# A change to a kernel

A Trainium2 kernel in Tile. Each change is traced through the code before it is run; then its result is given, and at the end why.

## The inputs

From the reference program:

~~~python
D_MODEL = 1024
BATCH = 1
SEQ = 512
DEPTH = 1
D_MIX = D_MODEL
ATTN_WIDTH = D_MIX // 2
HEAD_DIM = 64
N_HEADS = ATTN_WIDTH // HEAD_DIM
CONV_WIDTH = D_MIX - ATTN_WIDTH
CONV_GROUPS = CONV_WIDTH // HEAD_DIM
CONV_K = 31
D_IN = 3 * ATTN_WIDTH + N_HEADS + 2 * CONV_WIDTH
D_FF = int(math.ceil((8 * D_MODEL / 3) / 256) * 256)
Q_BLOCK = 128
N_MOD = 6
EPS = 1e-6
DEPTH_2 = 2
N_A_LAYERS = DEPTH_2 // 2
N_B_LAYERS = DEPTH_2 - N_A_LAYERS
M_EXPAND = 2
M_D_INNER = M_EXPAND * D_MODEL
M_HEADDIM = 64
M_HEADS = M_D_INNER // M_HEADDIM
M_GROUPS = 4
M_D_STATE = 128
M_D_CONV = 4
M_CHUNK = 128
M_CONV_DIM = M_D_INNER + 2 * M_GROUPS * M_D_STATE
M_IN_DIM = 2 * M_D_INNER + 2 * M_GROUPS * M_D_STATE + M_HEADS
SB_HEAD_DIM = 64
SB_HEADS = D_MODEL // SB_HEAD_DIM
SB_WIDTH = SB_HEADS * SB_HEAD_DIM
SB_BLOCK = 128
_drawn_inputs = setup_inputs
def setup_inputs(seed=0):
    out = dict(first_inputs(seed))
    for name, value in second_inputs(seed + 1).items():
        if name != "x":
            out[name + "_2"] = value
    return out
def setup_inputs(seed=0):
    import zlib
    import numpy as np
    out = dict(_drawn_inputs(seed))
    spreads = {}
    factors = {'conv_b': 8.0,
     'conv_ln_g': 3.706,
     'conv_ln_b': 8.0,
     'mix_pre_g': 2.847,
     'mix_post_g': 3.576,
     'ffn_pre_g': 2.721,
     'ffn_post_g': 4.053,
     'ada_b': 3.491,
     'ada_b_2': 4.789,
     'norm_g_2': 2.669,
     'm_conv_b_2': 8.0,
     'm_d_2': 11.914,
     'm_norm_g_2': 4.145,
     'kv_ada_b_2': 8.0,
     'kv_norm_g_2': 8.0}
    for name, (base, spread) in spreads.items():
        noise = np.random.default_rng([zlib.crc32(name.encode()), seed]).standard_normal(out[name].shape)
        drawn = base * np.exp(spread * noise) if base else spread * noise
        out[name] = __import__('jax').numpy.asarray(drawn.astype(out[name].dtype))
    for name, factor in factors.items():
        out[name] = (out[name] * factor).astype(out[name].dtype)
    return out
~~~

## The kernel

This version passes the check below. Parts that the changes do not touch are left out, as marked.

~~~python
from contextlib import ExitStack, nullcontext
from itertools import zip_longest
import concourse.bass as bass
import concourse.tile as tile
from concourse import mybir
from concourse._compat import with_exitstack
F32 = mybir.dt.float32
F32R = mybir.dt.float32r
I32 = mybir.dt.int32
BF16 = mybir.dt.bfloat16
AF = mybir.ActivationFunctionType
ALU = mybir.AluOpType
AX = mybir.AxisListType
P = 128
S = 512
D = 1024
NT = S // P
KD = D // P
EPS = 1e-6
NEG = -1.0e30
NRAW = 4
NRING = 4
# ... lines 23 to 32 stand in the diff
    "ffn.fin": 0, "ffn.load": 25, "ffn.osplit": -770, "ffn.split": -820, "ffn.sum": -370, "fin": 400, "fox.ba":
    220, "fox.bb": 0, "fox.bc": 410, "fox.bd": -400, "fox.be": 25, "fox.bf": 70, "fox.bl": -400, "fox.bn": 400,
    "fox.bp": 0, "fox.br": 10, "fox.colsum": 50, "fox.evac": 25, "fox.evac_t": -110, "fox.fin": 90, "fox.load":
    -200, "fox.osplit": 400, "fox.split": 0, "fox.tap": 25, "gate": -180, "keys": -860, "ln": 35, "load": 170,
    "mamba.ba": -230, "mamba.bb": -60, "mamba.bc": 40, "mamba.bd": 200, "mamba.be": 100, "mamba.bf": -400,
    "mamba.bl": -200, "mamba.bn": 0, "mamba.bp": 0, "mamba.br": 0, "mamba.colsum": 65, "mamba.evac": 160,
    "mamba.evac_t": -25, "mamba.fin": -50, "mamba.load": -360, "mamba.osplit": -100, "mamba.split": 25,
    "mamba.sum": -410, "mod": -55, "norm": 50, "off": -10, "osplit": -100, "rows": 200, "sb.evac": 400, "sb.fin":
    -90, "sb.load": 0, "sb.osplit": 50, "sb.split": -410, "sb.sum": 5, "sb_attend": -10, "scores_last": 350,
# ... lines 42 to 48 stand in the diff
            "l2 f3 p3 l3")
class Unit:
    def __init__(self, w, k0, nk, c0, nc, big=False, whole=False):
        self.src = w[k0 * P : (k0 + nk) * P, c0 : c0 + nc].rearrange("(k p) c -> p k c", p=P)
        self.nk, self.nc, self.big, self.whole = nk, nc, big, whole
        self.parts = None
# ... lines 55 to 58 left out
class Out:
    def __init__(self, b, w, ktiles, acts, big=()):
        self.b, self.acts, self.ktiles = b, acts, ktiles
        self.units = [b.add(Unit(w, k, 1, 0, D, big=i in big)) for i, k in enumerate(ktiles)]
        self.n = len(ktiles)
        self.nsplit, self.sp, self.pss, self.next = 0, {}, {}, [0] * NT
    def split(self, i):
        nc = self.b.nc
        if i // 2 not in self.sp:
            self.sp[i // 2] = self.b.big(F32R)
# ... lines 69 to 72 left out
    def steps(self, ts, ks, ahead=0):
        def step(t, hf, i):
            b = self.b
            if t not in self.pss:
                self.pss[t] = [b.psum("pa" if t < 2 else "ps") for _ in range(2)]
            while self.nsplit <= i:
                with b.prio("osplit"):
                    self.split(self.nsplit)
            wh, wl = b.take(self.units[i])
            if self.nsplit <= min(ks[-1] + ahead, self.n - 1):
                with b.prio("osplit"):
                    self.split(self.nsplit)
            sp, j = self.sp[i // 2], i % 2
            tb, cs = slice(t * P, (t + 1) * P), slice(hf * 512, hf * 512 + 512)
            b.mm3(self.pss[t][hf], sp[:, j, tb], sp[:, 2 + j, tb], wh[:, 0, cs], wl[:, 0, cs], i == 0, i == self.n - 1)
            if t == NT - 1 and hf == 1:
                b.drop(self.units[i])
        for t in ts:
            self.next[t] = ks[-1] + 1
        return [lambda t=t, hf=hf, i=i: step(t, hf, i) for t in ts for hf in (0, 1) for i in ks]
    def last(self, t):
        return self.steps([t], range(self.next[t], self.n))
    def rest(self, i0):
        steps = []
        for i in range(i0, self.n - 4, 2):
            steps += self.steps(range(NT), (i, i + 1), 2)
        return steps + self.steps((0, 1), (self.n - 4, self.n - 3), 2)
class Body:
    def __init__(self, ctx, tc, A, out):
        self.tc, self.nc, self.A, self.out = tc, tc.nc, A, out
        pool = lambda name, bufs, **kw: ctx.enter_context(tc.tile_pool(name=name, bufs=bufs, **kw))
        self.cp = pool("cp", 1)
# ... lines 105 to 107 left out
        self.bp = pool("bp", 2)
# ... lines 109 to 112 left out
        self.ps = pool("ps", 4, space=bass.MemoryType.PSUM)
        self.dram = pool("dram", 1, space=bass.MemoryType.DRAM)
# ... lines 115 to 118 left out
        self.nload = self.nsplit = self.nraw = self.ring = 0
        self.mods = {}
        self.delayed, self.late = [], []
        self.summing = False
    def instructions(self):
        return list(self.nc.cur_bb.bb.instructions)
# ... lines 125 to 130 stand in the diff
            e = str(i.engine)
            if e in prev:
                self.order(i, prev[e])
            prev[e] = i
    def behind(self, n, m):
        ins = self.instructions()
        last = {str(i.engine): i for i in ins[:m]}
        for i in ins[n:]:
            if str(i.engine) in last:
                self.order(i, last[str(i.engine)])
    def run(self, *lists):
        order = [((i + 0.5) / len(l), n, f) for n, l in enumerate(lists) for i, f in enumerate(l)]
        for _, _, f in sorted(order, key=lambda o: o[:2]):
            f()
            self.pump()
    def prio(self, name):
        n = PRIO.get(self.stage + "." + name, PRIO.get(name, 0))
        return self.tc.high_priority(n) if n else nullcontext()
    def at(self, name, steps):
        def f(step):
            with self.prio(name):
                step()
        return [lambda step=step: f(step) for step in steps]
    def urgent(self, f):
        with self.prio("chain"):
            f()
    def side(self, *lists):
        for z in zip_longest(*lists):
# ... lines 159 to 164 left out
    def psum(self, tag="ps"):
        return self.ps.tile([P, 512], F32, tag=tag, name=self.nm(tag))
    def w512(self, dt=F32):
        return self.wk.tile([P, 512], dt, tag="w512", name=self.nm("w"))
    def big(self, dt=F32):
        return self.lp.tile([P, 4, 512], dt, tag="big", name=self.nm("b"))
# ... lines 171 to 173 left out
    def add(self, u):
        self.plan.append(u)
# ... lines 176 to 180 left out
    def load(self, upto=None):
        while self.nload < (len(self.plan) if upto is None else upto) and self.nraw < NRAW:
# ... lines 183 to 185 left out
            with self.prio("load"):
                self.nc.sync.dma_start(u.raw.rearrange("p (k c) -> p k c", k=u.nk), u.src)
            u.at = self.clock
            self.nload += 1
            self.nraw += 1
    def split(self, u):
# ... lines 192 to 200 left out
        if u.big:
            b = self.big(F32R).rearrange("p a b -> p (a b)")
# ... lines 203 to 257 left out
        mm(ps, lhsT=lh, rhs=rh, start=first, stop=False)
        mm(ps, lhsT=lh, rhs=rl, start=False, stop=False)
        mm(ps, lhsT=ll, rhs=rh, start=False, stop=last)
    def proj_f(self, w, c0, ncol, act, evac):
        steps = []
        for u0 in range(0, ncol, 256):
# ... lines 264 to 266 left out
            for j0 in range(0, un, P):
                box = []
                def step(k, j0=j0, m=min(P, un - j0), kk=kk, un=un, u0=u0, units=units, box=box):
                    if k == 0:
                        box.append(self.psum("pa"))
# ... lines 272 to 277 left out
                    if k == KD - 1:
                        with self.prio("evac"):
                            evac((u0 + j0) // P, box[0])
                steps += [lambda k=k, f=step: f(k) for k in range(KD)]
        return steps
    def proj_32(self, w, c0, act, bias, evac):
# ... lines 284 to 286 left out
        def step(k0):
            if k0 == 0:
                box.append(self.psum("pa"))
# ... lines 290 to 298 left out
        def out():
            x = self.w512()
            nc.scalar.activation(x, box[0], AF.Identity, bias=bias())
            ps = self.psum()
            for c in range(NT):
                nc.tensor.transpose(ps[:, c * P : (c + 1) * P], x[:, c * P : (c + 1) * P], self.ident)
            evac(ps.rearrange("p (c k n) -> p c n k", c=NT, k=4))
        return [lambda: step(0), lambda: step(4)], out
    def proj_t(self, w, c0, act, evac, first=False):
        units = [self.add(Unit(w, k0, 2, c0, 512, big=first and k0 < 4)) for k0 in range(0, KD, 2)]
        pss = {}
        def step(t, k):
            if k == 0:
                pss[t] = self.psum("pa")
# ... lines 313 to 319 left out
            if k == KD - 1:
                if first:
                    self.late.append(lambda: evac(t, pss[t]))
                else:
                    with self.prio("evac_t"):
                        evac(t, pss[t])
# ... lines 326 to 328 left out
    def consts(self):
        nc, cp = self.nc, self.cp
        t = lambda sh, dt, n: cp.tile(sh, dt, name=n, tag=n)
        self.ident = t([P, P], F32, "ident")
        nc.gpsimd.memset(self.ident, 1.0)
        nc.gpsimd.affine_select(out=self.ident, in_=self.ident, pattern=[[-1, P]], base=0, channel_multiplier=1,
                                compare_op=ALU.is_equal, fill=0.0)
        self.identb = t([P, P], BF16, "identb")
        nc.vector.tensor_copy(self.identb, self.ident)
        self.own = t([P, S], BF16, "own")
        nc.vector.memset(self.own[:, : S - P], 0.0)
        nc.vector.tensor_copy(self.own[:, S - P :], self.ident)
# ... lines 341 to 343 left out
        nc.vector.memset(zf, 0.0)
        mf = self.w512()[:, :P]
        nc.gpsimd.affine_select(out=mf, in_=zf, pattern=[[-1, P]], base=0, channel_multiplier=1,
                                compare_op=ALU.is_ge, fill=NEG)
        self.mask_le = t([P, P], BF16, "mask_le")
        nc.vector.tensor_copy(self.mask_le, mf)
# ... lines 350 to 355 stand in the diff
        for b in (0, 32):
            nc.gpsimd.affine_select(out=e[b : b + 32, :], in_=e[b : b + 32, :], pattern=[[-1, 32]], base=0,
                                    channel_multiplier=1, compare_op=ALU.is_equal, fill=0.0)
        self.E = t([P, 32], F32R, "E")
        nc.vector.tensor_copy(self.E, e)
    def rows_to_cols(self, rows, name):
        nc = self.nc
        n = sum(r.shape[0] for r in rows)
        st = self.w512()
        o = 0
        for r in rows:
            nc.sync.dma_start(st[o : o + r.shape[0], 0:P], r)
            o += r.shape[0]
        c = self.cp.tile([P, n], F32, name=name, tag=name)
        def f(ps=None):
            ps = self.psum() if ps is None else ps
            nc.tensor.transpose(ps[:, :n], st[:n, 0:P], self.ident[:n, :n])
            nc.vector.tensor_copy(c, ps[:, :n])
        return c, f
    def bcast_row(self, row):
        t = self.bp.tile([P, D], F32, tag="bc", name=self.nm("bc"))
        self.nc.sync.dma_start(t, row.partition_broadcast(P))
        return t
    def colsum(self, out, parts):
# ... lines 380 to 383 left out
    def ada_sums(self, w, c0, c, fin):
        nc = self.nc
        box = {}
        def step(k):
            def f(raw):
                if k == 0:
                    self.summing = True
                    box["a"] = self.bp.tile([P, D], F32, tag="bc", name=self.nm("acc"))
                acc, ck = box["a"], c[:, k : k + 1]
                if k == 0:
                    nc.vector.tensor_scalar(acc, raw, ck, None, ALU.mult)
                else:
                    nc.vector.scalar_tensor_tensor(acc, raw, ck, acc, ALU.mult, ALU.add)
                if k == KD - 1:
                    self.after(16, lambda: fin(acc))
            return f
        return [Sums(w, k, c0, step(k)) for k in range(KD)]
    def ada_cols(self, w, c0, c, bias, gain, name):
        nc = self.nc
        def fin(acc):
            ps = self.psum()
            with self.prio("colsum"):
                for j in range(KD):
                    self.colsum(ps[:, j : j + 1], [acc[:, j * P : (j + 1) * P]])
            g = self.cp.tile([P, KD], F32, name=name, tag=name)
            b = self.v[bias]
# ... lines 410 to 416 left out
        return self.ada_sums(w, c0, c, fin)
    def ada_row(self, w, c0, brow, grow, c, name):
        nc = self.nc
        def fin(acc):
# ... lines 421 to 425 left out
            def bias():
                for hf in range(2):
                    hs = slice(hf * 512, hf * 512 + 512)
                    nc.vector.tensor_tensor(acc[0:1, hs], acc[0:1, hs], b[hf][0:1, :], ALU.add)
            def row():
                ps, s = self.psum()[:, :256], self.w512()[:, :256]
                with self.prio("colsum"):
                    for j in range(4):
                        nc.tensor.matmul(ps[32 * j : 32 * j + 32, :], lhsT=self.ones[:, 0:32],
                                         rhs=acc[:, j * 256 : j * 256 + 256], start=True, stop=True)
# ... lines 436 to 450 left out
        self.nc.scalar.activation(junk, src, AF.Square, scale=scale, accum_out=dst)
# ... lines 452 to 462 left out
    def rsqrt(self, m, new):
        nc = self.nc
        i, y, u, mh = new(), new(), new(), new()
        steps = [
# ... lines 467 to 477 left out
        ps = self.psum()
# ... lines 479 to 525 left out
        def f():
            G, Sh = (self.mods[n] for n in mod)
            y = [v.rearrange("p (k c) -> p k c", k=4) for v in xn]
            for k in range(4):
                for i in range(2):
                    g, s = G[:, 4 * i + k : 4 * i + k + 1], Sh[:, 4 * i + k : 4 * i + k + 1]
                    if i == 0:
                        nc.vector.tensor_scalar(y[i][:, k, :], pt[i][:, k, :], g, s, ALU.mult, ALU.add)
                    else:
                        nc.scalar.activation(y[i][:, k, :], pt[i][:, k, :], AF.Identity, scale=g, bias=s)
                if k == 3:
                    for i in range(2):
                        hi, lo = h()[0][i][:, :, tb], h()[1][i][:, :, tb]
                        nc.scalar.copy(hi, y[i])
                        nc.gpsimd.tensor_tensor(lo, y[i], hi.bitcast(F32), ALU.subtract)
            if keep is not None:
                for i in range(2):
                    (nc.scalar.copy, nc.vector.tensor_copy)[i](keep()[i][:, :, tb], pt[i])
# ... lines 544 to 570 left out
        nc.scalar.activation(e, e, AF.Exp, scale=-1.0)
# ... lines 572 to 581 left out
    def stack(self, hi, lo, src, r, scale=None):
# ... lines 583 to 598 left out
    def qk(self, ps, qs, ks, kx, t, mask, extra=None):
# ... lines 600 to 611 left out
    def pv(self, Ps, v, c0, done, tag="pa"):
        nc = self.nc
        box, pts = {}, {}
        def trans(s, e):
            if s == 0 and e == 0:
                box["po"] = self.psum(tag)
            N = S - s * P
            ps = self.psum()
            for t in range(s, NT):
                nc.tensor.transpose(ps[:, (t - s) * P : (t - s + 1) * P], Ps()[e][t][:, s * P : (s + 1) * P], self.ident)
            pts[s, e] = self.w512()
            (nc.scalar.copy, nc.vector.tensor_copy)[e](pts[s, e][:, :N], ps[:, :N])
        def mms(s):
            for e in (0, 1):
                c = c0 + 64 * e
                nc.tensor.matmul(box["po"][64 * e : 64 * e + 64, s * P :], lhsT=v[:, s, c : c + 64],
                                 rhs=pts[s, e][:, : S - s * P], start=s == 0, stop=s == NT - 1)
        steps = []
        for i in range(8 + LAG):
            def f(i=i):
                if i < 8:
                    trans(i // 2, i % 2)
                if i >= LAG and (i - LAG) % 2:
                    mms((i - LAG) // 2)
            steps.append(f)
        return steps + [lambda: done(box["po"])]
    def fox(self):
        nc, A = self.nc, self.A
        w = A["w_in"][0]
        act = lambda: self.h
        h = self.h = self.new_h()
        got = {}
        keep = lambda n: lambda j, ps: got.__setitem__(n, ps)
        cu = []
        for k in range(KD):
            cu.append(self.add(Unit(w, k, 1, 1544 + P, 7 * P)))
        c3 = self.proj_f(w, 1544, P, act, keep("val"))
        self.sums = (self.ada_cols(A["ada_w"][0], 4 * D, self.c1, "bG2", "gG2", "G2")
                     + self.ada_cols(A["ada_w"][0], 3 * D, self.c1, "bS2", None, "S2")
                     + self.ada_row(A["ada_w"][0], 2 * D, A["ada_b"][:, 2 * D : 3 * D], A["mix_post_g"], self.c1, "g1"))
        v = []
        pv = self.proj_t(w, 1024, act, lambda t, ps: nc.scalar.copy(v[0][:, t, :], ps))
        lf = []
        def ef(ps):
# ... lines 656 to 660 left out
            lf.append(f)
        pf, f1 = self.proj_32(w, 1536, act, lambda: self.b_f, ef)
        X, Y, Q = [], [], []
        for i in range(4):
            def eq(j, ps):
                X.append(self.big(F32R))
                if not Y:
                    Y.append(self.big(F32R))
# ... lines 669 to 672 left out
                    self.stack_k(X[-1][:, 2 + e, :], Y[0][:, 2 * (i % 2) + e, :], ps, e)
            self.rate = RATE[i]
            Q.append((self.proj_f(w, i * P, P, act, eq), self.proj_f(w, 512 + i * P, P, act, ek)))
        self.rate = 1
        y, at = [], []
        out = Out(self, A["w_o"][0], list(range(8)),
# ... lines 679 to 714 stand in the diff
        for k in range(KD):
# ... lines 716 to 722 stand in the diff
            if k == 1:
                self.ada_raw(KD - 1)
            hk, lk = h[0][k // 4][:, k % 4, :], h[1][k // 4][:, k % 4, :]
            prods = [(j, a, b) for a, b in ((wh, hk), (wl, hk), (wh, lk)) for j in (0, 4, 1, 5, 2, 6, 3)]
            if k + 2 < KD:
                self.first_sums(k + 2, 0)
            for i, (j, a, b) in enumerate(prods):
# ... lines 730 to 736 left out
                nc.tensor.matmul(acc[j], lhsT=a[:, 0, j * P : j * P + P], rhs=b, start=k == 0 and i < 7,
                                 stop=k == KD - 1 and i >= 14)
                if k == KD - 1 and i >= 14 and j in (3, 4, 5, 6):
                    sg = sigmoid(acc[j])
                    if j > 3:
                        tp.append(conv(j - 3, acc[j - 4], sg))
            if k == KD - 2:
# ... lines 744 to 761 stand in the diff
        def f2():
            ps = self.psum()
            for c in range(NT):
                for b in range(c + 1):
                    nc.tensor.matmul(ps[:8, c * P : (c + 1) * P], lhsT=lf[0][:, 8 * b : 8 * b + 8],
                                     rhs=self.U if b == c else self.ones, start=b == 0, stop=b == c)
            nc.scalar.mul(hl[0:8, :], ps[:8, :], -1.0)
            nc.vector.scalar_tensor_tensor(hl[32:40, :], ps[:8, :], -1.0, hl[0:8, :].bitcast(F32),
# ... lines 770 to 778 stand in the diff
            pr[i] = Ps, rs, ri = self.probs(), self.small(8), self.small(8)
            def step(t, e):
                N = (t + 1) * P
                hh = 2 * i + e
                ps = self.psum()
                self.qk(ps, X[i][:, e, :], X[i][:, 2 + e, :], Y[0][:, 2 * (i % 2) + e, :], t, self.mask_le,
                        (self.E[:, hh : hh + 1].to_broadcast([P, P]), hl))
                nm = self.small()
                nc.vector.reduce_max(nm, ps[:, :N], AX.X, negate=True)
                nc.scalar.activation(Ps[e][t], ps[:, :N], AF.Exp, bias=nm,
                                     accum_out=rs[:, 2 * t + e : 2 * t + e + 1])
                if t == NT - 1 and e == 1:
                    nc.vector.reciprocal(ri, rs)
            return [lambda t=t, e=e: step(t, e) for t in range(NT) for e in (0, 1)]
        def attend(i, tag="pa"):
            def done(ps):
                row = self.psum()
                for t in range(NT):
                    for e in (0, 1):
                        nc.tensor.matmul(row[64 * e : 64 * e + 64, t * P : (t + 1) * P], rhs=self.ident,
                                         lhsT=pr[i][2][:, 2 * t + e : 2 * t + e + 1].to_broadcast([P, 64]),
                                         start=True, stop=True)
                R = self.w512()
                nc.scalar.copy(R, row)
                nc.vector.tensor_tensor(at[0][:, i, :], ps, R, ALU.mult)
            return self.pv(lambda: pr[i][0], v[0], i * P, done, tag)
        main = [q for i in range(1, 4) for q in Q[i]]
        box = {}
        def mean():
            s = [self.w512(), self.w512()]
            nc.gpsimd.tensor_tensor(s[0], yc[:, 0, :], yc[:, 1, :], ALU.add)
            nc.vector.tensor_tensor(s[1], yc[:, 2, :], yc[:, 3, :], ALU.add)
            nc.gpsimd.tensor_tensor(s[0], s[0], s[1], ALU.add)
            mu = self.psum()
            nc.tensor.matmul(mu, lhsT=self.ones, rhs=s[0], start=True, stop=True)
            for ct in range(4):
                nc.vector.scalar_tensor_tensor(yc[:, ct, :], mu, -1.0 / 512.0, yc[:, ct, :], ALU.mult, ALU.add)
        def square(ct):
            sq = box["sq", ct] = self.w512()
            nc.scalar.activation(sq, yc[:, ct, :], AF.Square)
            if ct % 2:
                nc.gpsimd.tensor_tensor(sq, box["sq", ct - 1], sq, ALU.add)
            if ct == 3:
                nc.gpsimd.tensor_tensor(sq, box["sq", 1], sq, ALU.add)
        def factor():
            ps, m = self.psum(), self.small(4)
            with self.prio("colsum"):
                for t in range(NT):
                    self.colsum(ps[:, t : t + 1], [box["sq", 3][:, t * P : (t + 1) * P]])
            nc.vector.tensor_scalar(m, ps[:, 0:NT], 1.0 / 512.0, EPS, ALU.mult, ALU.add)
            r, steps = self.rsqrt(m, lambda: self.small(4))
            self.side(steps)
            box["r"] = self.w512()
            nc.scalar.copy(box["r"], self.as_row(r))
        def scale(ct):
            (nc.vector, nc.gpsimd)[ct % 2].tensor_tensor(yc[:, ct, :], yc[:, ct, :], box["r"], ALU.mult)
            nc.scalar.activation(yc[:, ct, :], yc[:, ct, :], AF.Silu, scale=self.v_ln_g[:, ct : ct + 1],
                                 bias=self.v_ln_b[:, ct : ct + 1])
        ln = [mean] + [lambda ct=ct: square(ct) for ct in range(4)] + [factor]
# ... lines 838 to 851 stand in the diff
    def ffn(self):
        nc, A = self.nc, self.A
        w = A["w_ffn_in"][0]
        a2, kw = A["ada_w_2"], A["kv_ada_w_2"]
        F = 2816
        g, gt, box = [], {}, {}
# ... lines 858 to 861 left out
        def eut(t, ps):
            nc.vector.tensor_tensor(gt[t], ps, gt[t], ALU.mult)
            pt = self.psum()
            for j in range(4):
                nc.tensor.transpose(pt[:, j * P : (j + 1) * P], gt[t][:, j * P : (j + 1) * P], self.ident)
            nc.scalar.copy(g[0][:, :, t * P : (t + 1) * P], pt.rearrange("p (j c) -> p j c", j=4))
        self.first["ffn"] = self.proj_t(w, 0, act, egt, first=True)
        self.sums = (self.ada_row(A["ada_w"][0], 5 * D, A["ada_b"][:, 5 * D : 6 * D], A["ffn_post_g"], self.c1, "g2")
# ... lines 870 to 874 left out
        main = []
        for u0 in range(512, F, 256):
# ... lines 877 to 880 left out
            def eu(j, ps, gs=gs, u0=u0):
                i = u0 // P + j
                if i // 4 == len(g):
                    g.append(self.big())
                nc.vector.tensor_tensor(g[i // 4][:, i % 4, :], ps, gs[j], ALU.mult)
            main += self.proj_f(w, u0, 256, act, eg) + self.proj_f(w, F + u0, 256, act, eu)
        out = Out(self, A["w_ffn_out"][0], list(range(F // P)), lambda k: g[k // 4][:, k % 4, :])
# ... lines 888 to 890 left out
        g.append(self.big())
        self.run(ut)
        self.run(main)
# ... lines 894 to 896 left out
    def mamba(self):
        nc, A = self.nc, self.A
        cp = self.cp
        T = lambda sh, n, dt=F32: cp.tile(sh, dt, tag=n, name=n)
        w = A["m_in_w_2"][0]
        act = lambda: self.h
        got, z, xsT, BC, yT = {}, {}, {}, [], []
        mw, mb = lambda: self.m_conv_w, lambda: self.v_mconv_b
        def ez(g):
            def f(t, ps):
                if t == 0:
                    z[g] = self.big()
                nc.scalar.activation(z[g][:, t, :], ps, AF.Silu)
            return f
        def conv(idx, dst):
            def f(j, ps):
                i = idx + j
                cv = self.w512()
                nc.scalar.activation(cv, ps, AF.Identity, scale=mw()[:, 72 + i : 73 + i], bias=mb()[:, i : i + 1])
                for d in (1, 2, 3):
                    m = (3 - d) * 24 + i
                    nc.vector.scalar_tensor_tensor(cv[:, d:], ps[:, : S - d], mw()[:, m : m + 1], cv[:, d:],
                                                   ALU.mult, ALU.add)
                nc.scalar.activation(dst(j), cv, AF.Silu)
            return f
        def dst(g):
            def f(j):
                if j == 0:
                    xsT[g] = self.big()
                return xsT[g][:, j, :]
            return f
        def pxbc(g):
            return (self.proj_f(w, 4096 + g * P, P, act, conv(16 + g, lambda j: BC[0][:, 2 * (g % 2), :]))
                    + self.proj_f(w, 4608 + g * P, P, act, conv(20 + g, lambda j: BC[0][:, 2 * (g % 2) + 1, :]))
                    + self.proj_f(w, 2048 + g * 512, 512, act, conv(4 * g, dst(g))))
        self.first["mamba"] = self.proj_t(w, 0, act, ez(0), first=True)
        QT = []
# ... lines 934 to 946 left out
        main = [pxbc(0)]
# ... lines 948 to 989 left out
        def ssd(g):
# ... lines 991 to 995 left out
            def scores():
                ps = self.psum()
                for cs in cs_:
                    nc.tensor.matmul(ps[:, cs], lhsT=B()[:, cs], rhs=C()[:, cs], start=True, stop=True)
                box["sc"] = self.w512()
                nc.scalar.copy(box["sc"], ps)
# ... lines 1002 to 1004 left out
            def bt():
# ... lines 1006 to 1014 left out
            def rows(i):
                box["M", i] = self.big()
                nc.sync.dma_start(box["M", i].rearrange("p a b -> p (a b)"),
                                  cumd[0:1, (2 * g + i) * 4 * S : (2 * g + i + 1) * 4 * S].partition_broadcast(P))
            def decay(i):
# ... lines 1020 to 1022 left out
                nc.gpsimd.affine_select(out=m4, in_=m4, pattern=[[0, NT], [1, P]], base=0, channel_multiplier=-1,
                                        compare_op=ALU.is_ge, fill=-NEG)
                for c, cs in enumerate(cs_):
                    nc.scalar.activation(m[:, cs], m[:, cs], AF.Exp, scale=-1.0,
                                         bias=QT[0][:, 1, 32 * c + hh : 32 * c + hh + 1])
# ... lines 1028 to 1119 left out
    def sb(self):
        nc, A = self.nc, self.A
# ... lines 1122 to 1125 left out
            def f(t, ps):
                if t == 0:
                    vs.append(self.big())
                nc.scalar.copy(vs[hf][:, t, :], ps)
# ... lines 1130 to 1138 left out
        Q = []
# ... lines 1140 to 1168 left out
        def scores(i):
            Ps = pr[i] = self.probs()
            def step(t, e):
                N = (t + 1) * P
                ps = self.psum()
                self.qk(ps, X[i][:, e, :], X[i][:, 2 + e, :], Y[0][:, 2 * (i % 2) + e, :], t, None)
                pr_, R = Ps[e][t], self.w512()
                nc.scalar.activation(R[:, :N], ps[:, :N], AF.Sigmoid, scale=-1.0)
                nc.scalar.activation(pr_, ps[:, :N], AF.Sigmoid)
                nc.vector.tensor_tensor_scan(R[:, 0:N][:, ::-1], R[:, 0:N][:, ::-1], self.own[:, S - N : S][:, ::-1], 0.0,
                                             ALU.mult, ALU.max)
                nc.gpsimd.tensor_tensor(pr_[:, : N - 1], pr_[:, : N - 1], R[:, 1:N], ALU.mult)
                nc.gpsimd.memset(pr_[:, N - 1 : N], 0.0)
            return [lambda t=t, e=e: step(t, e) for t in range(NT) for e in (0, 1)]
        def attend(i, tag="pa"):
            def done(ps):
                if i % 4 == 0:
                    ots.append(self.big())
                nc.vector.tensor_tensor(ots[i // 4][:, i % 4, :], ps, zt[i], ALU.mult)
            return self.pv(lambda: pr[i], vs[i // 4], i % 4 * P, done, tag)
        def keys(i):
            def step(e):
                if e == 0:
                    X.append(self.big(F32R))
                    if not Y:
                        Y.append(self.big(F32R))
                self.stack_k(X[i][:, 2 + e, :], Y[0][:, 2 * (i % 2) + e, :], ks[i // 4][:, i % 4, :], e)
            return [lambda: step(0), lambda: step(1)]
        self.run(Q[0][0] + Q[0][1], keys(0))
        for i in range(7):
            self.run(Q[i + 1][0], self.at("sb_attend", attend(i - 1)) if i else [], self.at("keys", keys(i + 1)))
            self.run(Q[i + 1][1], self.at("sb_scores", scores(i)))
        self.run(out.steps((0, 1), (0, 1)), self.at("attend_last", attend(6)))
        self.run(out.steps((0, 1), (2, 3)), self.at("scores_last", scores(7)))
        self.run(out.steps((0, 1), (4, 5)), self.at("attend_last", attend(7, "ps")))
        gate = self.mods["gs"]
        fg = self.bcast_row(A["final_g_2"].unsqueeze(0))
        nc.scalar.activation(self.small(), self.ones[:, 0:1], AF.Sqrt, scale=0.0)
        def end(t):
# ... lines 1208 to 1216 left out
            nc.scalar.mul(o[0], o[0], r)
# ... lines 1218 to 1220 left out
        self.run(out.steps((0,), (6, 7)))
        end(0)
        self.run(out.steps((1,), (6, 7)))
        end(1)
        self.run(out.steps((2,), range(8)))
        end(2)
        self.run(out.steps((3,), range(8)))
        end(3)
    def startup(self):
        nc, A, cp = self.nc, self.A, self.cp
        rows = lambda ap: ap.rearrange("a (n p) -> (a n) p", p=P)
        aw, ab = A["ada_w"][0], A["ada_b"]
        st = self.w512()
        nc.sync.dma_start(st[0:8, 0:P], rows(A["c"]))
        nc.scalar.dma_start(st[8:24, 0:P], rows(ab[:, 0 : 2 * D]))
        sg = self.w512()
        nc.scalar.dma_start(sg[0:8, 0:P], rows(A["mix_pre_g"]))
        for t in range(NT):
            nc.sync.dma_start(self.x[:, t, :], A["x"][0, t * P : (t + 1) * P, :])
        self.consts()
        def warm(i):
            if WARM[i]:
                ps = self.psum()
            for _ in range(WARM[i]):
                nc.tensor.matmul(ps, lhsT=self.own[:, 0:P], rhs=self.own, start=True, stop=True)
        def ada_raw(k):
            v = raws[k] = self.big().rearrange("p a (k c) -> p (a k) c", c=256)
            for b in (0, 1):
                nc.sync.dma_start(v[:, :, b * P : (b + 1) * P],
                                  aw[:, b * D + k * P : b * D + k * P + P].rearrange("(k p) c -> p k c", p=P))
        raws, accs = {}, {}
        for k in range(KD - 1):
# ... lines 1253 to 1260 stand in the diff
        nc.scalar.activation(self.c1, ps[:, 0:8], AF.Silu)
        nc.scalar.activation(self.small(), self.ones[:, 0:1], AF.Sqrt, scale=0.0)
        v0 = cp.tile([P, 24], F32, name="v0", tag="v0")
        nc.vector.tensor_copy(v0[:, 0:8], ps[:, 8:16])
        nc.vector.tensor_scalar(v0[:, 8:16], ps[:, 16:24], 1.0, None, ALU.add)
        warm(7)
        xT = [self.big(), self.big()]
        ss = [self.small(4), self.small(4)]
        for t in range(NT):
            if t == 1:
                ps = self.psum()
                nc.tensor.transpose(ps[:, 0:8], sg[:8, 0:P], self.ident[:8, :8])
# ... lines 1273 to 1278 left out
            for i in range(2):
                ps = self.psum("pa" if t % 2 else "ps")
                for k in range(4):
                    nc.tensor.transpose(ps[:, k * P : (k + 1) * P],
                                        self.x[:, t, i * 512 + k * P : i * 512 + (k + 1) * P], self.ident)
# ... lines 1284 to 1286 left out
        sums = self.psum("pa")
# ... lines 1288 to 1302 left out
        def first_sums(k, part):
            raw = raws[k]
            if part == 0:
                accs[k] = acc, p, p2 = [self.w512()[:, :256] for _ in range(3)]
                for i, a in enumerate((p, p2)):
                    nc.scalar.mul(a, raw[:, i, :], self.c1[:, i : i + 1])
                nc.gpsimd.tensor_tensor(p, p, p2, ALU.add)
                nc.vector.tensor_scalar(acc, raw[:, 2, :], self.c1[:, 2:3], None, ALU.mult)
            acc, p, _ = accs[k]
            for kk in ((3, 4), (5, 6, 7))[part]:
                nc.vector.scalar_tensor_tensor(acc, raw[:, kk, :], self.c1[:, kk : kk + 1], acc, ALU.mult, ALU.add)
            if part == 1:
                nc.vector.tensor_tensor(acc, acc, p, ALU.add)
        def first_ones(k):
            for b in (0, 1):
                self.colsum(sums[:, 2 * k + b : 2 * k + b + 1], [accs[k][0][:, b * P : (b + 1) * P]])
# ... lines 1319 to 1322 left out
        def first_cols(k, between=None):
# ... lines 1324 to 1329 left out
            nc.scalar.activation(hi, v, AF.Identity, scale=g, bias=s)
            if between:
                between()
            nc.scalar.activation(y, v, AF.Identity, scale=g, bias=s)
# ... lines 1334 to 1346 left out
        nc.vector.reciprocal(q, q)
        nc.vector.tensor_tensor(u, q, q, ALU.mult)
        nc.vector.tensor_tensor(u, u, mh, ALU.mult)
        nc.vector.scalar_tensor_tensor(r, u, 1.5, q, ALU.subtract, ALU.mult, reverse0=True)
        return r
    def vectors(self):
# ... lines 1353 to 1366 stand in the diff
            nc.gpsimd.memset(v, 0.0)
            nc.sync.dma_start(v[0:n, :], A[b].rearrange("a n -> n a"))
        nc.sync.dma_start(self.Db, A["m_d_2"][0:1, :].partition_broadcast(P))
        def step():
            for f in (f0, f1, f2):
                f()
            nc.scalar.activation(self.c2, cr[:, 32:40], AF.Silu)
        return step
    def build(self):
        cp = self.cp
        self.x = cp.tile([P, NT, D], F32, name="x", tag="x")
        self.c1 = cp.tile([P, KD], F32, name="c1", tag="c1")
        self.c2 = cp.tile([P, KD], F32, name="c2", tag="c2")
# ... lines 1380 to 1388 left out
_INS = [
    "x", "c", "w_in", "b_f", "conv_w", "conv_b", "conv_ln_g", "conv_ln_b", "w_o", "w_ffn_in", "w_ffn_out",
    "mix_pre_g", "mix_post_g", "ffn_pre_g", "ffn_post_g", "ada_w", "ada_b", "c_2", "ada_w_2", "ada_b_2", "norm_g_2",
    "m_in_w_2", "m_conv_w_2", "m_conv_b_2", "m_dt_bias_2", "m_a_log_2", "m_d_2", "m_norm_g_2", "m_out_w_2",
    "kv_ada_w_2", "kv_ada_b_2", "kv_norm_g_2", "kv_w_2", "sb_in_w_2", "sb_out_w_2", "final_g_2",
]
_OUT = (1, S, D)
# ... lines 1396 to 1410 left out
~~~

## The check

Each version is built for the chip and then run in the instruction-level simulator with its race detector on. The run must end, and the outputs must be finite and agree with the reference within bounds. A version can fail by a data race, a semaphore race, a deadlock, NaN or inf, wrong values, a read of memory that it has not written, or a refusal by the build. The simulator fills memory that was never written with NaN and refuses most reads of bytes that still belong to an earlier tile. Tile gives a tile its slot at its first write; tiles of one tag take their slots in the order in which the code first writes them, while other ready work may be reordered; a deadlock over slots is found when the kernel is built.

## Change 1, to the kernel above

~~~diff
--- before.py
+++ after.py
@@ -23,10 +23,9 @@
 DMA_STEPS = (5, 12)
 LAG = 4
 LO = {"conv": (1, 3), "fox": (1, 2), "ffn": (0, 1), "mamba": (0, 1), "sb": (0, 1), "start": (2, 3)}
-NTAP = (30, 30, 0, 0)
 PRIO = {
     "attend": 15, "attend_last": 190, "ba": 100, "bb": -800, "bc": 200, "bd": 100, "be": 25, "bf": -770, "bl":
-    -400, "bn": 90, "bp": -200, "br": -5, "bt": -50, "chain": 100, "colsum": 50, "conv.evac": 20, "conv.fin": 200,
+    -400, "bn": 90, "bp": -200, "br": -5, "bt": -50, "chain": 100, "colsum": 50, "conv_mm": 3000, "conv.evac": 20, "conv.fin": 200,
     "conv.split": 0, "conv.sum": -100, "conv.tap": -800, "decay": -860, "erows": 190, "evac": -390, "evac_t": 430,
     "factor": 400, "ffn.ba": 40, "ffn.bb": -400, "ffn.bc": 200, "ffn.bd": -25, "ffn.be": 0, "ffn.bf": -25,
     "ffn.bl": 210, "ffn.bn": 100, "ffn.bp": -20, "ffn.br": 0, "ffn.colsum": 0, "ffn.evac": 400, "ffn.evac_t": -25,
@@ -42,7 +41,6 @@
     "split": -25, "state": 420, "sum": -70, "trans": -15, "xs": -15
 }
 RATE = (1, 2, 2, 4)
-TAPS = (4, 9, 11, 4, 5, 4, 1, 2, 8, 3, 8, 13, 0, 5, 7, 7, 8, 18, 11, 0, 6, 0, 0, 0, 0, 0)
 WARM = (5, 1, 1, 1, 4, 0, 6, 5)
 AHEAD = 11
 BOUNDARY = ("m0 a0 b0 m1 m2 a1 c0 n0 e0 c1 a2 r0 n1 f0 e1 r1 m3 c2 a3 n2 p0 e2 f1 c3 n3 e3 r2 l0 f2 p1 l1 r3 p2 "
@@ -125,6 +123,9 @@
     def order(self, i, prev):
         self.tc.add_manual_dep(i, prev.name, mybir.DependencyInfo(
             mybir.DependencyClass.NoSync, mybir.DependencyReason.DATA), reason="order")
+    def wait(self, i, prev):
+        self.tc.add_manual_dep(i, prev.name, mybir.DependencyInfo(
+            mybir.DependencyClass.Sync, mybir.DependencyReason.DATA), reason="wait")
     def in_order(self):
         prev = {}
         for i in self.instructions():
@@ -350,6 +351,11 @@
         self.U = t([P, P], F32, "U")
         nc.gpsimd.affine_select(out=self.U, in_=self.ones, pattern=[[1, P]], base=0, channel_multiplier=-1,
                                 compare_op=ALU.is_ge, fill=0.0)
+        self.E4 = t([P, 32], F32, "E4")
+        nc.gpsimd.memset(self.E4, 1.0)
+        for b in range(0, P, 32):
+            nc.gpsimd.affine_select(out=self.E4[b : b + 32, :], in_=self.E4[b : b + 32, :], pattern=[[-1, 32]], base=0,
+                                    channel_multiplier=1, compare_op=ALU.is_equal, fill=0.0)
         e = self.w512()[:, :32]
         nc.gpsimd.memset(e, 0.0)
         nc.gpsimd.memset(e[:64, :], 1.0)
@@ -679,36 +685,41 @@
                   lambda k: at[0][:, k, :] if k < 4 else y[0][:, k - 4, :], big=range(4))
         assert not self.sums
         yield
-        taps, ptaps = [], []
         def sigmoid(gate):
             sg = self.w512()
             nc.scalar.activation(sg, gate, AF.Sigmoid)
             return sg
+        ud = [self.dram.tile([P, S + 4], F32, name=f"u{ct}", tag=f"u{ct}") for ct in range(4)]
+        taps = []
         def conv(ct, val, sg):
-            u = us[:, ct, :]
+            u = self.w512()
             nc.vector.tensor_tensor(u, val, sg, ALU.mult)
-            def tap(d):
-                wc = self.conv_w[:, (30 - d) * 4 + ct : (30 - d) * 4 + ct + 1]
-                acc = yc[:, ct, d:]
-                def f():
-                    with self.prio("tap"):
-                        g()
-                def g():
-                    if d == 0:
-                        nc.scalar.activation(acc, u, AF.Identity, scale=wc, bias=self.v_conv_b[:, ct : ct + 1])
-                    elif d <= NTAP[ct - 1]:
-                        nc.vector.scalar_tensor_tensor(acc, u[:, : S - d], wc, acc, ALU.mult, ALU.add)
-                    else:
-                        p = self.w512()[:, : S - d]
-                        nc.scalar.mul(p, u[:, : S - d], wc)
-                        nc.gpsimd.tensor_tensor(acc, acc, p, ALU.add)
-                return f
-            tap(0)()
-            return [tap(d) for d in range(1, 31)]
-        def some(l, n):
-            r, l[:n] = l[:n], []
-            return r
+            nc.sync.dma_start(ud[ct][:, 4:], u)
+            u4 = self.big()
+            loads = [nc.sync.dma_start(u4[32 * s : 32 * s + 32, :, :],
+                                       ud[ct][:, 1 + s : 1 + s + S].rearrange("(g c) x -> c g x", g=4))
+                     for s in range(4)]
+            def products():
+                ps = self.psum()
+                with self.prio("conv_mm"):
+                    for m in range(8):
+                        for g in range(4):
+                            i = nc.tensor.matmul(ps[32 * g : 32 * g + 32, 4 * m :], lhsT=taps[ct // 2][:, ct % 2, 7 - m, g, :],
+                                                 rhs=u4[:, g, : S - 4 * m], start=m == 0, stop=m == 7)
+                            if m == g == 0:
+                                for l in loads:
+                                    self.wait(i.ins, l.ins)
+                nc.scalar.activation(yc[:, ct, :], ps, AF.Identity, bias=self.v_conv_b[:, ct : ct + 1])
+            return products
+        def diagonals():
+            w4 = self.conv_w.rearrange("p (m t g) -> p m t g", m=8, t=4)
+            for i in range(2):
+                taps.append(self.big().rearrange("p a b -> p (a b)").rearrange("p (t m g c) -> p t m g c", t=2, m=8, g=4))
+                for t in range(2):
+                    nc.gpsimd.tensor_tensor(taps[i][:, t], w4[:, :, 2 * i + t, :].unsqueeze(3).to_broadcast([P, 8, 4, 32]),
+                                            self.E4.unsqueeze(1).unsqueeze(1).to_broadcast([P, 8, 4, 32]), ALU.mult)
         self.stage = "start"
+        self.u_pads = [u[:, 0:4] for u in ud]
         self.startup()
         acc = [self.psum("pa" if j < 3 else "ps") for j in range(7)]
         tp = []
@@ -716,7 +727,7 @@
             wh, wl = self.take(cu[k])
             self.drop(cu[k])
             if k == KD - 1:
-                yc, us = self.big(), self.big()
+                yc = self.big()
                 y.append(yc)
             self.advance()
             self.load()
@@ -744,18 +755,17 @@
                 self.conv_step(self.first_psum[:, P:])
         self.in_order()
         n = len(self.instructions())
-        taps += [t for z in zip(*tp[:2]) for t in z]
-        ptaps += tp[2]
         self.stage = "conv"
+        diagonals()
         vectors = self.vectors()
-        self.run(c3, some(taps, TAPS[0]), some(ptaps, TAPS[1]))
+        self.run(c3)
         self.behind(n, m)
         vectors()
-        tp = conv(0, got["val"], sg)
-        ptaps[:] = [t for z in zip_longest(ptaps, tp) for t in z if t]
+        tp.append(conv(0, got["val"], sg))
         self.stage = "fox"
         v.append(self.big())
-        self.run(pv, some(taps, TAPS[2]), some(ptaps, TAPS[3]))
+        self.run(pv[:8])
+        self.run(pv[8:], tp[:3])
         self.run(pf)
         hl = self.w512(F32R)
         nc.gpsimd.memset(hl.bitcast(F32), 0.0)
@@ -770,9 +780,9 @@
                                            ALU.mult, ALU.subtract)
         self.run(Q[0][0][:4])
         self.urgent(f1)
-        self.run(Q[0][0][4:] + Q[0][1][:4], some(taps, TAPS[4]), some(ptaps, TAPS[5]))
+        self.run(Q[0][0][4:] + Q[0][1][:4], tp[3:])
         self.urgent(f2)
-        self.run(Q[0][1][4:], some(taps, TAPS[6]), some(ptaps, TAPS[7]))
+        self.run(Q[0][1][4:])
         at.append(self.big())
         pr = {}
         def scores(i):
@@ -838,14 +848,12 @@
         ln += [lambda ct=ct: scale(ct) for ct in range(4)]
         idle = [lambda: None]
         for i in range(3):
-            n = TAPS[8 + 4 * i :]
-            self.run(main[2 * i], self.at("attend", attend(i - 1)) if i else [], some(taps, n[0]), some(ptaps, n[1]))
-            self.run(main[2 * i + 1], self.at("scores", scores(i)) + idle, some(taps, n[2]), some(ptaps, n[3]))
-        self.run(out.steps((0, 1), (0, 1)), self.at("attend_last", attend(2, "ps")), some(taps, TAPS[20]),
-                 some(ptaps, TAPS[21]))
-        self.run(out.steps((0, 1), (2,)), self.at("scores_last", scores(3)) + idle, taps, ptaps)
-        self.run(self.at("attend_last", attend(3, "ps")), self.at("ln", ln[:6]))
-        self.run(out.steps((0, 1), (3,)) + out.steps((2, 3), range(4)), self.at("ln", ln[6:]))
+            self.run(main[2 * i], self.at("attend", attend(i - 1)) if i else [], self.at("ln", ln[:1] if i else []))
+            self.run(main[2 * i + 1], self.at("scores", scores(i)) + idle, self.at("ln", ln[1:6] if i == 1 else ln[6:] if i else []))
+        self.run(out.steps((0, 1), (0, 1)), self.at("attend_last", attend(2, "ps")))
+        self.run(out.steps((0, 1), (2,)), self.at("scores_last", scores(3)) + idle)
+        self.run(self.at("attend_last", attend(3, "ps")))
+        self.run(out.steps((0, 1), (3,)) + out.steps((2, 3), range(4)))
         self.run(out.steps((0, 1), (4, 5)))
         self.h = self.new_h()
         self.boundary(out, lambda: self.mods["g1"], True, ("G2", "S2"), act, self.first["ffn"])
@@ -1253,8 +1261,20 @@
             ada_raw(k)
             if k < NRAW:
                 self.load(k + 1)
-        cw, self.conv_step = self.rows_to_cols([A["conv_w"][0].rearrange("t (n p) -> (t n) p", p=P), rows(A["conv_b"])], "cw")
-        self.conv_w, self.v_conv_b = cw[:, 0:124], cw[:, 124:128]
+        sw = self.w512()[:, : P + 4]
+        nc.gpsimd.memset(sw[0:16, 0:32], 0.0)
+        nc.gpsimd.memset(sw[:, P:], 0.0)
+        for i in range(8):
+            s0 = int(i == 0)
+            nc.sync.dma_start(sw[16 * i : 16 * i + 16, 32 * s0 : P].rearrange("g (s c) -> g s c", c=32),
+                              A["conv_w"][0][4 * i + s0 - 1 : 4 * i + 3, :].rearrange("s (g c) -> g s c", c=32))
+        for u in self.u_pads:
+            nc.sync.dma_start(u, sw[:, P:])
+        self.conv_w = cp.tile([P, P], F32, name="cw", tag="cw")
+        def conv_step(ps):
+            nc.tensor.transpose(ps[:, :P], sw[:, :P], self.ident)
+            nc.vector.tensor_copy(self.conv_w, ps[:, :P])
+        self.conv_step = conv_step
         warm(0)
         ps = self.psum()
         nc.tensor.transpose(ps[:, :24], st[:24, 0:P], self.ident[:24, :24])
@@ -1353,14 +1373,15 @@
         nc, A, cp = self.nc, self.A, self.cp
         rows = lambda ap: ap.rearrange("a (n p) -> (a n) p", p=P)
         ab, b2, kb = A["ada_b"], A["ada_b_2"], A["kv_ada_b_2"].unsqueeze(0)
-        cr, f0 = self.rows_to_cols([rows(A["conv_ln_g"]), rows(A["conv_ln_b"]), rows(A["m_conv_b_2"]), rows(A["c_2"])], "vec")
+        cr, f0 = self.rows_to_cols([rows(A["conv_ln_g"]), rows(A["conv_ln_b"]), rows(A["m_conv_b_2"]), rows(A["c_2"]),
+                                    rows(A["conv_b"])], "vec")
         self.m_conv_w, f1 = self.rows_to_cols([A["m_conv_w_2"][0].rearrange("t (n p) -> (t n) p", p=P)], "m_conv_w")
         bg, f2 = self.rows_to_cols([rows(ab[:, 3 * D : 5 * D]), rows(A["ffn_pre_g"]), rows(b2[0:1, 0 : 2 * D]),
                                     rows(A["norm_g_2"]), rows(b2[1:2, 0 : 2 * D]), rows(kb),
                                     rows(A["kv_norm_g_2"].unsqueeze(0))], "bg")
         for i, n in enumerate(("bS2", "bG2", "gG2", "bSm", "bGm", "gGm", "gGs", "bSs", "bGs", "bSk", "bGk", "gGk")):
             self.v[n] = bg[:, 8 * i : 8 * i + 8]
-        self.v_ln_g, self.v_ln_b, self.v_mconv_b = cr[:, 0:4], cr[:, 4:8], cr[:, 8:32]
+        self.v_ln_g, self.v_ln_b, self.v_mconv_b, self.v_conv_b = cr[:, 0:4], cr[:, 4:8], cr[:, 8:32], cr[:, 40:44]
         self.b_f, self.dt_bias, self.Db = (cp.tile([P, n], F32, name=s, tag=s)
                                            for n, s in ((1, "b_f"), (1, "dt_bias"), (32, "Db")))
         for v, n, b in ((self.b_f, 8, "b_f"), (self.dt_bias, 32, "m_dt_bias_2")):
~~~

### Trace

1. Hunks in order.
   - `NTAP` and `TAPS` go, and `conv_mm: 3000` enters `PRIO`.
   - `wait` adds a Sync manual edge.
   - `consts` gains `E4`, [128,32] F32 in `cp`.
   - `fox` gets four DRAM tiles `u0..u3` of [128,516], a new `conv` (tag `w512` for `u`, tag `big` for `u4`, one `ps` bank in `products`), and `diagonals` (two `big` tiles).
   - `us` goes; the tap lists become `tp[:3]` and `tp[3:]`.
   - `ln` moves into the head loop.
   - `startup` builds `sw` and `self.conv_w`, and writes the pads.
   - `vectors` takes over `v_conv_b`, as columns 40:44.

2. Is `E4` right? `memset(self.E4, 1.0)` is followed, for b = 0, 32, 64, 96, by a select on 32 partitions that keeps value p - c == 0. The result is four stacked 32x32 identities. It starts on quadrant boundaries, lies in SBUF and is used by GpSimd, and it adds 128 bytes per partition. All 128 rows are filled.

3. Is every byte of `sw` written before the transpose?
   - For i=0, `s0=1`: partitions 0:16, columns 32:128 come from rows 0:3, three blocks of 32.
   - The memset fills [0:16, 0:32].
   - For i=3: partitions 48:64 get rows 11:15. For i=7: partitions 112:128 get rows 27:31, the end of the 31 taps.
   - 512 channels / 32 gives g = 16, the partition count of each slice.
   - Columns 128:132 are zeroed on all partitions.
   
   The [128,128] block is complete. Its transpose gives `conv_w[32s+c, 16i+G]` = w[4i+s-1, 32G+c], with zero for tap -1.

4. Does `self.conv_step(self.first_psum[:, P:])` still fit? The new function takes `ps` positionally and writes `ps[:, :P]`, 128 columns. The removed code wrote `n` = 124+4 = 128 columns to the same place, so the extent is the same. `conv_w` is copied at k = 6, and `diagonals()` stands after the loop.

5. Diagonals: `(m t g)` is 8*4*4 = 128. `w4[:, :, 2*i+t, :]` is [P,8,4], broadcast to [P,8,4,32]. G = 4t+g matches channel 128t+32g+c. The output is 8*4*32 = 1024 elements, two per `big` of 2048. Each operand has a partition dim and three free dims, and all are in SBUF, so GpSimd may do it. `taps[ct // 2]` with `ct % 2` selects tile ct.

6. Is the convolution the same sum?
   - DRAM column j holds u[j-4]. Load s takes columns 1+s to 1+s+512, so partition 32s+c of `u4` at x holds u[x+s-3].
   - The last load ends at 516, exactly the row length.
   - Output x in trip m reads x-4m, so the delay is d = 4m+3-s.
   - The weight at 7-m is tap 4(7-m)+s-1 = 27-4m+s = 30-d.
   - m=0: d = 0..3. m=3: d = 12..15. m=7: d = 28..31, where d=31 meets the zero tap.
   - Outputs below 4m would need u at a negative index, so leaving them out is right.
   - Negative indices at x=4m reach columns 1..3, the pads.
   
   The identity holds for all 31 taps.

7. Are the pads written before they are read? `self.u_pads` is set before `self.startup()`, whose loop writes columns 0:4 of each tile. The `u` store writes 4:516. Both are accesses of pool tiles traced before the loads, and Tile tracks RAW through tile access history. DMA queues alone do not order a read after a write; the Trainium skill's DMA page says a dependent DMA needs the earlier one's completion semaphore. Tile generates it from the traced overlap, so the reads are ordered.

8. SBUF side of the loads: destination `u4[32s:32s+32]` steps partitions in dim 0 only, then g and x. The source permutation is on the DRAM side. The four loads fill all 128 partitions. The first matmul reads all of them for g=0, and `self.wait(i.ins, l.ins)` doubles those edges. The other matmuls have their own tracked reads. Whether the handles carry `.ins` is not shown; the use is ordinary and nothing printed contradicts it.

9. PSUM: `ps[32g:32g+32, 4m:]` has 512-4m columns, and `rhs` is `: S - 4m`, equal. Do the four groups in one bank clear each other? As the Trainium skill's PSUM page says, `first_mm` clears the bank only on the quadrants written, and these groups are on different quadrants. m=0 starts each quadrant over all 512 columns, and later trips add. lhsT is [128,32] and rhs [128,N], both F32. ScalarE evacuates behind a tracked edge.

10. Bias: `products` reads `v_conv_b` only when called. `vectors = self.vectors()` sets it, and `vectors()` emits the transpose before the first product. Rows: 4+4+24+8 = 40, then conv_b's 4, so `cr[:, 40:44]` is right and c_2 stays at 32:40.

11. Which product gets which operands? The last seven products run j = 0,4,1,5,2,6,3. Conv calls at j=4,5,6 append ct=1,2,3; j=3 leaves `sg` for ct=0, appended after `c3`. So `tp[:3]` and `tp[3:]` cover all four before `ln`.

12. `ln` placement: i=0 runs none. i=1 runs `mean`, then squares and `factor`. i=2 runs `ln[:1]` again, then the four scales. Is the second `mean` a fault? `yc` is already centred, so the mean found is near rounding size and its subtraction changes almost nothing. `box["sq", 3]` was consumed before. The rewrite is between `square` and `scale` on tracked bytes, so it is redundant but harmless. `out` reads `y[0]` from tile 4 on, after the loop.

13. Could `big` slots run out? The new sequence is u4(1..3), taps 0 and 1, u4(0), v, with `yc` first written in product 1. Near the peak that is eight, plus X[0]. Startup holds seven `raws` and two `xT`, nine, before the sums. Products need no later `big`: product 1 waits on its `u4`, `taps[0]`, a bank, `yc` and `v_conv_b`, all earlier in code. When the products end, u4 and taps are released. The slot count is left out, so the sum cannot be closed.

14. `w512`: `u` is released after its store. `box["r"]` now lives across main[4] and attend(1), holding one slot longer beside `hl`. Its release waits for the second `mean`, whose two w512 slots free themselves. Bufs are left out.

15. Queue order: `in_order` adds edges along program order, including the store and loads on sync. A store waits for the earlier multiply, and a load for the earlier store. No edge points backwards. `behind` likewise points to earlier instructions. High priority moves `conv_mm` only when its inputs allow.

16. Weighing: no printed line yields a certain fault. The riskiest new access is the shifted read of `ud` across the pads and data, ordered by the tracked overlap with `nc.sync.dma_start(u, sw[:, P:])` and the store. The remaining risk is a slot deadlock on `big` or `w512`, whose counts are unseen, then a builder refusal in `wait`. The forecast is a pass.

Verdict before the run: it passes the check (chance of passing: 75 in 100).

### Result

The version passed the check. It also gave the right result on a Trainium2 chip.

## Why change 1 passed

A near version produced NaN or inf:

~~~text
NonfiniteError: u1_95 has 384 nan elements, 0.5859375%
~~~

From that version to this one:

~~~diff
--- before.py
+++ after.py
@@ -720,6 +720,6 @@
                                             self.E4.unsqueeze(1).unsqueeze(1).to_broadcast([P, 8, 4, 32]), ALU.mult)
         self.stage = "start"
+        self.u_pads = [u[:, 0:4] for u in ud]
         self.startup()
-        self.u_pads = [u[:, 0:4] for u in ud]
         acc = [self.psum("pa" if j < 3 else "ps") for j in range(7)]
         tp = []
@@ -1262,13 +1262,16 @@
             if k < NRAW:
                 self.load(k + 1)
-        sw = self.w512()[:, :P]
+        sw = self.w512()[:, : P + 4]
         nc.gpsimd.memset(sw[0:16, 0:32], 0.0)
+        nc.gpsimd.memset(sw[:, P:], 0.0)
         for i in range(8):
             s0 = int(i == 0)
-            nc.sync.dma_start(sw[16 * i : 16 * i + 16, 32 * s0 :].rearrange("g (s c) -> g s c", c=32),
+            nc.sync.dma_start(sw[16 * i : 16 * i + 16, 32 * s0 : P].rearrange("g (s c) -> g s c", c=32),
                               A["conv_w"][0][4 * i + s0 - 1 : 4 * i + 3, :].rearrange("s (g c) -> g s c", c=32))
+        for u in self.u_pads:
+            nc.sync.dma_start(u, sw[:, P:])
         self.conv_w = cp.tile([P, P], F32, name="cw", tag="cw")
         def conv_step(ps):
-            nc.tensor.transpose(ps[:, :P], sw, self.ident)
+            nc.tensor.transpose(ps[:, :P], sw[:, :P], self.ident)
             nc.vector.tensor_copy(self.conv_w, ps[:, :P])
         self.conv_step = conv_step
@@ -1380,8 +1383,4 @@
             self.v[n] = bg[:, 8 * i : 8 * i + 8]
         self.v_ln_g, self.v_ln_b, self.v_mconv_b, self.v_conv_b = cr[:, 0:4], cr[:, 4:8], cr[:, 8:32], cr[:, 40:44]
-        z = self.w512()[:, 0:4]
-        nc.gpsimd.memset(z, 0.0)
-        for u in self.u_pads:
-            nc.sync.dma_start(u, z)
         self.b_f, self.dt_bias, self.Db = (cp.tile([P, n], F32, name=s, tag=s)
                                            for n, s in ((1, "b_f"), (1, "dt_bias"), (32, "Db")))
~~~

The easiest place to break is the left padding of the DRAM copies. The load for shift `s` takes `ud[ct][:, 1 + s : 1 + s + S]`, but `u` is stored only from column 4. At s=0 it therefore reads pad columns 1, 2 and 3.

`conv(1)`, `conv(2)` and `conv(3)` issue their loads inside the last product loop, before `vectors = self.vectors()`. The near version set `self.u_pads` after `self.startup()` and wrote the pads inside `vectors`, so these loads came first in the code and read memory never written, which the simulator holds as NaN.

The message fits: `u1_95` is the copy for ct=1, the first one called. 128 rows × 3 columns = 384 elements, and 384 / (128 × 512) = 0.5859375%. It does not print the instruction, so the s=0 load is an inference from that count; s=1 would give 256 and s=2 would give 128.

The passing version sets `self.u_pads` before `self.startup()`, zeroes `sw[:, P:]` and issues `nc.sync.dma_start(u, sw[:, P:])` there, ahead of every load. The rule comes from the code and the message: Tile orders a read after writes already traced, and cannot supply a write that the code places later.

The trace in hindsight. Step 7 decided it: it asked who writes columns 0:4 before the loads and closed that with the pad loop in `startup`; step 6 had found that columns 1..3 are read. Step 16 named the same access as the riskiest.

Step 13 leaves out the four `big` tiles of `self.h`, which the projections of `fox` read throughout. The other recounted numbers hold.

Steps 13 and 14 rest on left-out pool sizes, and step 8 on how the builder treats `.ins`. The pass settles these doubts: the build found no slot deadlock and accepted the edges. The chip result was right as well, and the second `mean` of step 12 stayed within the bounds.

To carry over. When a convolution reads a padded DRAM copy at shifted offsets, find the lowest column any load touches and check that the pad write stands in the code before the first such load, including loads issued inside an earlier loop than the setup routine.
